# A change to a kernel

A Trainium2 kernel in raw Bass. Each change is traced through the code before it is run; then its result is given, and at the end why.

## The inputs

From the reference program:

~~~python
D_MODEL = 1024
BATCH = 1
SEQ = 256
DEPTH = 1
EPS = 1e-6
CHUNK = 128
SSD_INNER = D_MODEL
SSD_HEADDIM = 64
SSD_HEADS = SSD_INNER // SSD_HEADDIM
SSD_GROUPS = 2
SSD_STATE = 128
SSD_CONV = 4
SSD_CONV_DIM = SSD_INNER + 2 * SSD_GROUPS * SSD_STATE
LRU_WIDTH = D_MODEL
LRU_BLOCKS = 4
LRU_BLOCK = LRU_WIDTH // LRU_BLOCKS
LRU_CONV = 4
LRU_C = 8.0
RET_HEADS = 4
RET_QK_DIM = D_MODEL // (2 * RET_HEADS)
RET_V_DIM = D_MODEL // RET_HEADS
RET_WIDTH = RET_HEADS * RET_V_DIM
ROPE_BASE = 10000.0
FFN_DIM = 3 * D_MODEL
FFN_CONV = 3
N_BRANCHES = 3
IN_SPLITS = (SSD_INNER, SSD_CONV_DIM, SSD_HEADS, LRU_WIDTH, LRU_WIDTH,
             RET_HEADS * RET_QK_DIM, RET_HEADS * RET_QK_DIM, RET_WIDTH, RET_WIDTH,
             N_BRANCHES * D_MODEL)
IN_PROJ_DIM = sum(IN_SPLITS)
DEPTH_2 = 2
CTX_LEN = 256
GRID_W = 64
CONV_W = D_MODEL // 4
CONV_K = 31
MLSTM_DH = 64
MLSTM_W = D_MODEL // 4
MLSTM_HEADS = MLSTM_W // MLSTM_DH
MLSTM_CHUNK = 64
DIFF_DH = 64
Q_BLOCK = 128
def setup_inputs(seed=0):
    out = dict(first_inputs(seed))
    for name, value in second_inputs(seed + 1).items():
        if name != "x":
            out[name + "_2"] = value
    return out
def setup_inputs(seed=0):
    import zlib
    import numpy as np
    out = dict(_drawn_inputs(seed))
    spreads = {}
    factors = {'ssd_conv_b': 3.247,
     'ssd_norm': 4.365,
     'lru_b_a': 8.0,
     'lru_b_i': 8.0,
     'norm_ffn': 3.254,
     'ffn_conv_b': 4.229,
     'norm1_g_2': 5.349,
     'norm2_g_2': 4.538,
     'conv_b_2': 7.593,
     'conv_ln_g_2': 8.0,
     'conv_ln_b_2': 8.0,
     'mlstm_norm_g_2': 8.0,
     'diff_norm_g_2': 7.104,
     'final_g_2': 2.966}
    for name, (base, spread) in spreads.items():
        noise = np.random.default_rng([zlib.crc32(name.encode()), seed]).standard_normal(out[name].shape)
        drawn = base * np.exp(spread * noise) if base else spread * noise
        out[name] = jnp.asarray(drawn.astype(out[name].dtype))
    for name, factor in factors.items():
        out[name] = (out[name] * factor).astype(out[name].dtype)
    return out
~~~

## The kernel

This version passes the check below. Parts that the changes do not touch are left out, as marked.

~~~python
import math
from contextlib import ExitStack
import numpy as np
import concourse.bass as bass
from concourse import mybir
F32 = mybir.dt.float32
F32R = mybir.dt.float32r
U32 = mybir.dt.uint32
ALU = mybir.AluOpType
ACT = mybir.ActivationFunctionType
AX = mybir.AxisListType
P = 128
D = 1024
KT = D // P
T = 256
# ... lines 16 to 24 left out
ML_H, ML_D = 4, 64
# ... lines 26 to 29 left out
def small_columns():
    cols = {}
    at = 0
    def add(name, n):
        nonlocal at
        cols[name] = (at, n)
        at += n
    for name, n in (("norm_mix", 8), ("ssd_conv_w", 48), ("ssd_conv_b", 12), ("ssd_norm", 8), ("ssd_d", 8),
                    ("lru_conv_w", 32), ("lru_conv_b", 8), ("lru_b_a", 8), ("lru_b_i", 8), ("lru_lambda", 8),
                    ("norm_ffn", 8), ("ffn_conv_w", 72), ("ffn_conv_b", 24), ("norm_final", 8), ("final_g", 8),
                    ("cond", 16), ("dt_bias", 1), ("a_log", 1)):
        add(name, n)
    for l in range(LAYERS):
        for name, n in (("ada_b", 48), ("norm1", 8), ("norm2", 8), ("conv_w", 2 * CONV_K), ("conv_b", 2),
                        ("ln_g", 2), ("ln_b", 2), ("gate_b", 1), ("ml_norm", 1), ("df_norm", 1)):
            add(f"{name}{l}", n)
    return cols, at
SMALL, N_SMALL = small_columns()
def const_columns():
    cols = {}
    at = 0
    for name, n in (("ident", P), ("iota", P), ("iota16", 16), ("gather", 24)):
        cols[name] = (at, n)
# ... lines 53 to 61 stand in the diff
N_TABLE = 3072 + RET_H * 384
def shape_tables():
# ... lines 64 to 70 stand in the diff
    i = np.arange(P)
    put(c, CONST, "ident", np.eye(P, dtype=f))
    put(c, CONST, "iota", np.tile(i.astype(f), (P, 1)))
    rot = np.zeros((P, P), f)
    rot[i[1::2], i[0::2]] = -1.0
    rot[i[0::2], i[1::2]] = 1.0
    put(m, MIX, "rot", rot)
    tri = (i[None, :] >= i[:, None]).astype(f)
# ... lines 79 to 88 stand in the diff
    sel = np.zeros((SSD_H, SSD_H, P), f)
    for h in range(SSD_H):
        sel[h, h] = 1.0
    put(t, TABLE, "sel", sel)
    inv = (f(1.0) / (f(10000.0) ** np.linspace(0.0, 1.0, 64, dtype=f))).astype(f)
    ang = (np.arange(T, dtype=f)[:, None] * inv[None]).astype(f).T
    cos, sin = np.repeat(np.cos(ang), 2, 0), np.repeat(np.sin(ang), 2, 0)
    k_scale = f(P ** -0.5)
    put(t, TABLE, "ret_cos", cos)
    put(t, TABLE, "ret_sin", sin)
    put(t, TABLE, "retk_cos", cos * k_scale)
    put(t, TABLE, "retk_sin", sin * k_scale)
    gamma = np.log(1.0 - np.exp2(-5.0 - np.arange(RET_H)))
    s, l = i[:, None], np.arange(T)[None]
    full = np.stack([np.where(l >= s, np.exp(np.maximum(l - s, 0) * g), 0.0) for g in gamma], 1)
# ... lines 104 to 108 left out
    return {"consts": c, "mix_tables": m, "tables": t, "axial": rope.astype(f).reshape(P, 2 * T)}
# ... lines 110 to 117 left out
class Space:
    def __init__(self, tensor, size):
        self.tensor, self.size, self.at = tensor, size, 0
    def take(self, *shape):
        n = int(np.prod(shape))
        assert self.at + n <= self.size, (self.at, n, self.size)
        ap = self.tensor[:, self.at:self.at + n]
        self.at += n
        if len(shape) == 2:
            return ap.rearrange("p (a b) -> p a b", b=shape[1])
        if len(shape) == 3:
            return ap.rearrange("p (a b c) -> p a b c", b=shape[1], c=shape[2])
        return ap
def linker(eng, sem):
    n = [0]
    def link(ins):
        n[0] += 1
        ins.then_inc(sem, 1)
        eng.wait_ge(sem, n[0])
    return link
def build(nc, x, smalls, consts, mix_tables, tables, axial, w_in1, w_lru, w_br, w_o1, w_f1, w_f2, ada, w_in2,
          w_out2, w_q2, keys2, peer_u, peer_v, lam, out):
    ctx = ExitStack()
    with ctx:
        def sb(name, shape):
            return ctx.enter_context(nc.sbuf_tensor(name, shape, F32))
        def pair_of(name, shape):
            at = (nc.sbuf_base + 31) // 32 * 32
            return sb(name, shape), nc.alloc_sbuf_tensor_at(name + "_r", shape, F32R, offset=at)
# ... lines 147 to 158 left out
        arena_at = (nc.sbuf_base + 31) // 32 * 32
        arena = sb("arena", [P, n_arena])
        bank = [ctx.enter_context(nc.psum_tensor(f"bank{i}", [P, 512], F32)) for i in range(8)]
# ... lines 162 to 169 left out
        def mx(name):
            o, n = MIX[name]
            return MT[:, o - mix_at:o - mix_at + n]
# ... lines 173 to 220 left out
        def high(act, n0, m, a_hi):
# ... lines 222 to 224 left out
            act.activation(ring_hi[:, m % NH, :], ring[:, (n0 + m) % NS, :], ACT.Copy).then_inc(a_hi, 1)
        def low(eng, n0, m, a_hi, lows, pre=0):
            slot = (n0 + m) % NS
            eng.wait_ge(a_hi, m + 1 - pre)
            eng.tensor_tensor(ring_lo[:, slot, :], ring[:, slot, :], ring_hi[:, m % NH, :].bitcast(F32),
                              ALU.subtract).then_inc(lows, 1)
# ... lines 231 to 256 left out
        A = Space(arena, n_arena)
        x_in = ctx.enter_context(nc.semaphore("x_in"))
        smalls_in = ctx.enter_context(nc.semaphore("smalls_in"))
        tables_in = ctx.enter_context(nc.semaphore("first_tables_in"))
# ... lines 261 to 271 left out
        def part_high(act, gain, kt, made):
            act.activation(h_hi(kt), xl(kt), ACT.Copy, scale=gain(kt)).then_inc(made, 1)
        def part_low(dve, gain, kt, highs, made):
            dve.wait_ge(highs, kt + 1)
            dve.scalar_tensor_tensor(h_lo(kt), xl(kt), gain(kt), h_hi(kt).bitcast(F32), ALU.mult,
                                     ALU.subtract).then_inc(made, 1)
# ... lines 278 to 284 left out
        MT, mix_at = A.take(512), 0
# ... lines 286 to 302 left out
        mixer_mark = A.at
# ... lines 304 to 325 left out
        kinds += [(ACT.Copy, q_ret, i) for i in range(4)] + [(ACT.Copy, k_ret, i) for i in range(4)]
        kinds += [(ACT.Copy, v_ret, i) for i in range(8)] + [(ACT.Silu, z_gate, i) for i in range(8)]
# ... lines 328 to 346 left out
        pieces += [(MT[:, :], mix_tables[:, 0:512])]
        gain = column("norm_mix")
        side_ready = [ctx.enter_context(nc.semaphore(f"side_ready{i}")) for i in range(NSIDE)]
        with Phase("x_hi", "x_lo", "first_lo", "squares", "sums", "a_root", "by_act", "by_dve", "scaled", "a_chain", "v_chain",
                   "dt_soft", "a_hi", "p_lo", "side_done", "v_pad", "a_cond", "kept", "turned", "v_mods", "v_dt", "a_xbc",
                   "small_t", "v_small", "xs_t", "v_xs", "cb_ps", "v_cb", "bc_ps", "v_seg", "a_exp",
                   "v_m", "y_ps", "v_y", "v_yz", "a_ysq", "ysum", "a_yroot",
                   "v_yn", "rot_ps", "v_rot", "rotated", "vt_ps", "a_vt", "sc_ps", "v_sc", "r_ps",
# ... lines 355 to 358 left out
                small_t, v_small, xs_t, v_xs, cb_ps, v_cb, bc_ps, v_seg, a_exp, v_m, y_ps,
                v_y, v_yz, a_ysq, ysum, a_yroot, v_yn, rot_ps, v_rot, rotated, vt_ps, a_vt,
                sc_ps, v_sc, r_ps, a_y, a_sq, norm_ps, v_inv, a_rroot, v_retn, a_sp, v_sp, gates_ps,
# ... lines 362 to 366 left out
            def _(sp):
# ... lines 368 to 375 left out
                for b in range(NB):
                    stream(sp, b + 1)
                    if 1 <= b <= len(pieces):
                        dst, src = pieces[b - 1]
                        sp.dma_start(dst, src).then_inc(tables_in, 16)
# ... lines 381 to 386 left out
                sp.wait_ge(tables_in, 16 * len(pieces))
            @block.tensor
            def _(pe):
# ... lines 390 to 414 left out
                def turn_small():
                    pe.wait_ge(tables_in, 16 * len(pieces))
# ... lines 417 to 435 left out
                def broadcast(h):
# ... lines 437 to 439 left out
                    pe.matmul(bank[4][:, 0:T], table("sel")[0:SSD_H, h * P:(h + 1) * P], acsT,
                              start=True, stop=True).then_inc(bc_ps, 1)
# ... lines 442 to 453 left out
                def rotate(n):
# ... lines 455 to 459 left out
                    pe.matmul(bank[4][:, 0:T], mx("rot"), qk[n][0], start=True, stop=True).then_inc(rot_ps, 1)
# ... lines 461 to 471 left out
                def scores(h):
# ... lines 473 to 478 left out
                    pe.matmul(bank[5][:, T:384], k_ret[:, h, P:T], q_ret[:, h, P:T], start=True, stop=True).then_inc(sc_ps, 1)
# ... lines 480 to 591 left out
            def _(dve):
# ... lines 593 to 607 left out
                def scale(b, rows=P):
                    dve.wait_ge(blocks_done, n0 + b + 1)
                    ps = bank[b % 3][0:rows, 0:T]
                    return dve.tensor_tensor(ps, ps, rs[0:rows], ALU.mult)
# ... lines 612 to 648 left out
                def mask(g):
                    dve.wait_ge(cb_ps, g + 1)
                    dve.tensor_tensor(cb[:, g, :], bank[5 + g][:, 0:384], mx("causal"), ALU.mult).then_inc(v_cb, 1)
                def segment(h):
                    dve.wait_ge(bc_ps, h + 1)
# ... lines 654 to 681 left out
                def decay(h):
                    dve.wait_ge(sc_ps, h + 1)
# ... lines 684 to 791 left out
            def _(act):
# ... lines 793 to 795 left out
                act.activation(eps[:, 6:7], ones[:, 0:1], ACT.Copy)
# ... lines 797 to 813 left out
                def extras(b):
# ... lines 815 to 831 left out
                    if 39 <= b < 43:
                        p = b - 39
                        act.wait_ge(vt_ps, p + 1)
                        act.activation(v_tok[:, :, 2 * p * P:2 * (p + 1) * P].rearrange("p t (e c) -> p e t c", e=2),
                                       bank[5 + p % 2][:, :].rearrange("p (e t c) -> p e t c", e=2, t=TT),
                                       ACT.Copy).then_inc(a_vt, 1)
# ... lines 838 to 840 left out
                    if 45 <= b < 49:
                        h = b - 45
                        act.wait_ge(r_ps, h + 1)
                        act.activation(y_ret[:, 2 * h:2 * h + 2, :],
                                       bank[6][:, :].rearrange("p (t c) -> p t c", t=2), ACT.Copy).then_inc(a_y, 1)
# ... lines 846 to 895 left out
        def residual(n, rhs, gain=None, streams=(1,), parts=None, norm=None):
# ... lines 897 to 899 left out
            mark = A.at
# ... lines 901 to 955 left out
            A.at = mark
        def output_both(mix, sq, rs, mod):
            n0 = used[0]
            steps = [(s, d) for s in range(2) for d in range(KT)]
            with Phase("by_dve", "c_sq", "c_sum", "c_root", "c_chain", "c_normed", "c_high", "first_hi", "first_lo",
# ... lines 961 to 989 left out
                def _(dve):
# ... lines 991 to 995 left out
                    for i, (s, d) in enumerate(steps):
# ... lines 997 to 1008 left out
                        if 11 <= i < 15:
                            for kt in (2 * i - 22, 2 * i - 21):
                                dve.wait_ge(c_high, kt + 1)
                                dve.scalar_tensor_tensor(H_r[:, kt, 0, :], H[:, kt, 0, :], mod[:, 24 + kt, 0:1],
                                                         H_r[:, kt, 1, :].bitcast(F32), ALU.add, ALU.subtract)
# ... lines 1014 to 1021 left out
        A.at = mixer_mark
# ... lines 1023 to 1027 left out
        XH = nc.alloc_sbuf_tensor_at("h_high", [P, 2, KT, T], F32R, offset=arena_at + 4 * 2 * T)
        A.at = 2 * T + 2 * KT * T
# ... lines 1030 to 1096 left out
        with Phase("lam_in", "by_dve", "v_chain", "v_lam", "a_lam", "v_scale", "a_scale", "c_sq", "c_sum", "c_root", "c_normed",
# ... lines 1098 to 1155 left out
            def _(dve):
# ... lines 1157 to 1172 left out
                for l in range(LAYERS):
                    nl = lambda_of(l)
                    link(dve.tensor_tensor(nl, lam2[:, l, 1:2], lam2[:, l, 0:1], ALU.subtract))
                    link(dve.tensor_scalar(nl, nl, -lambda_init(l), None, ALU.add))
                for d in range(KT):
# ... lines 1178 to 1186 left out
                    if 4 <= d < 6:
                        for kt in range(4 * d - 16, 4 * d - 12):
                            dve.wait_ge(c_high, kt + 1)
                            dve.scalar_tensor_tensor(h_hi(kt), H[:, kt, 0, :], MODS[:, 0, kt, 0:1],
                                                     XH[:, 0, kt, :].bitcast(F32), ALU.add, ALU.subtract)
                    if d == KT - 2:
                        for m in range(NH):
                            low(dve, n0 + 24, m, first_hi, first_lo)
        used[0] += 24
        for l in range(LAYERS):
            last = l == LAYERS - 1
            lam_init = lambda_init(l)
            streams = (1,) if last else (0, 1)
            t0 = T if last else 0
            A.at = 0
            mod = MODS[:, l, :, :]
            nlam = lambda_of(l)
            layer_mark = A.at
            A.at = layer_mark
# ... lines 1206 to 1211 stand in the diff
            acc, csq, crs, u_sig = mix[:, 0:2, :], mix[:, 2:4, :], mix[:, 4, :], mix[:, 5:7, :]
            tmp = mix[:, 7, :].rearrange("p (a b) -> p a b", a=2)
            u_pad = A.take(2, 2, T + CONV_K - 1)
            mq, mk, mo = (A.take(2, 2 * T) for _ in range(3))
            fresh = A.take(2, 2 * T)
            g_tmp = A.take(2 * T)
# ... lines 1218 to 1223 stand in the diff
            v_aug = A.take(4, ML_H, ML_D + 1)
            dv_tok = A.take(4, 4 * P)
            ax_t = A.take(2, T)
            E = A.take(2, 2, 2 * T)
            fg, Lt, on = (E.rearrange("p a b c -> p (a b c)")[0:rows, i * 2 * T:(i + 1) * 2 * T] for i in range(3))
            htmp = A.take(4, ML_D)
            stats = A.take(2, 8)
            rec = A.take(2, 4)
            ms = A.take(32)
            dg = A.take(1)
            wb = A.take(2, 4, 2 * T)
            pT = A.take(2, 2 * T)
            yd = A.take(4, 4 * P)
            hs = A.take(4, ML_H, ML_D)
            d_sq = u_sig
# ... lines 1239 to 1244 left out
            def at(name, i):
# ... lines 1246 to 1248 left out
            def first_of(b):
                return t0 if names[b][0] in ("sig", "glu", "mo", "mq", "dq") else 0
# ... lines 1251 to 1254 left out
            tiles = list(range(t0 // P, 4))
# ... lines 1256 to 1280 left out
            def valued(s):
                return sum((h > 0 and k < 2) + (h == ML_H) for j, x in enumerate(head_slots) if x <= s for h, k in (divmod(j, 4),))
# ... lines 1283 to 1285 left out
            def spans(d, st):
                if d == 0:
                    r = [(max(st * P, t0), 2 * T)]
                elif st >= 2:
                    r = [(T, (st + 1) * P)]
                elif last:
                    r = [(T, 2 * T)]
                else:
                    r = [(0, 2 * T)] if st == 1 else [(0, P), (T, 2 * T)]
                return r
            def sources(d, tt):
                if d == 0:
                    return list(range(tt + 1))
                return list(range(tt, 2)) if tt < 2 else [0, 1] + list(range(tt, 4))
            n0 = used[0]
# ... lines 1301 to 1319 stand in the diff
                    pool.memset(Mx, 0.0)
                    pool.memset(on, 1.0).then_inc(padded, 1)
                    pool.memset(u_pad, 0.0).then_inc(padded, 1)
                    pool.memset(v_aug, 1.0).then_inc(padded, 1)
                    w = sm(f"conv_w{l}")
                    y = acc[:, 1, t0:].rearrange("p (s t) -> p s t", t=T)
                    part = g_tmp[:, t0:].rearrange("p (s t) -> p s t", t=T)
                    def tap(k):
                        src = u_pad[:, 1, streams[0]:, k:k + T]
                        if k == 0:
                            pool.wait_ge(by_dve, 3)
                            pool.tensor_scalar(y, src, w[:, 1:2], sm(f"conv_b{l}")[:, 1:2], ALU.mult, ALU.add).then_inc(p_tap, 1)
                        else:
                            if k > 1:
                                pool.wait_ge(p_tap, 2 * k - 1)
                            pool.tensor_scalar(part, src, w[:, 2 * k + 1:2 * k + 2], None, ALU.mult).then_inc(p_tap, 1)
                            pool.wait_ge(p_tap, 2 * k)
                            pool.tensor_tensor(y, y, part, ALU.add).then_inc(p_tap, 1)
# ... lines 1338 to 1347 left out
                def _(pe):
                    def evacuated(b):
                        pe.wait_ge(by_act if evac[b] == "act" else by_dve, evac[:b + 1].count(evac[b]))
                    def turn_state():
                        pe.wait_ge(v_state, 1)
                        for tt in range(4):
                            pe.transpose(bank[4][:, tt * rows:(tt + 1) * rows], ig[:, tt * P:(tt + 1) * P],
                                         ident[0:rows, 0:rows])
                        pe.wait_ge(a_en, 1)
                        for tt in range(4):
                            mm = pe.transpose(bank[4][:, (4 + tt) * rows:(5 + tt) * rows], En[:, tt * P:(tt + 1) * P],
                                              ident[0:rows, 0:rows])
                        mm.then_inc(tok_ps, 1)
                    def turn_values(s):
                        b = at(*turn_at[s])
                        pe.wait_ge(by_act, act_of(b))
                        if turned_by(s) > 1:
                            pe.wait_ge(a_vt, turned_by(s) - 1)
                        if any(x < s for x in share_slots):
                            pe.wait_ge(a_pt, sum(x < s for x in share_slots))
                        for tt in range(4):
# ... lines 1369 to 1375 stand in the diff
                        for e, x in enumerate(qk(h)):
                            mm = pe.matmul(bank[5][:, e * T:(e + 1) * T], mx("rot"), x, start=True, stop=True)
                        mm.then_inc(rot_ps, 1)
                    def step(b, s, kt):
                        k = slice(kt * P, (kt + 1) * P)
                        o, hi, lo = bank[b][:, s * T:(s + 1) * T], ring_hi[:, b, k], ring_lo[:, (n0 + b) % NS, k]
                        pe.matmul(o, hi, XH[:, s, kt, :], start=(kt == 0), stop=False)
                        pe.matmul(o, hi, H_r[:, kt, s, :], start=False, stop=False)
                        return pe.matmul(o, lo, XH[:, s, kt, :], start=False, stop=(kt == KT - 1))
                    def half_block(b, half):
                        a = first_of(b)
                        o = bank[bank_of(b)][:, a:].rearrange("p (s t) -> p s t", t=T)
                        hi, lo = ring_hi[:, b % NH, :], ring_lo[:, (n0 + b) % NS, :]
                        for kt in range(4 * half, 4 * half + 4):
                            k = slice(kt * P, (kt + 1) * P)
                            pe.matmul(o, hi[:, k], XH[:, a // T:, kt, :], start=(kt == 0), stop=False)
                            pe.matmul(o, hi[:, k], H_r[:, kt, a // T:, :], start=False, stop=False)
                            mm = pe.matmul(o, lo[:, k], XH[:, a // T:, kt, :], start=False, stop=(kt == KT - 1))
                        if half:
                            mm.then_inc(blocks_done, 1)
                    def broadcast(h, d):
# ... lines 1397 to 1406 stand in the diff
                            pe.wait_ge(by_act, max(act_of(at("mk", h // 2)), act_of(at("mq", h // 2))))
                        if st < 2:
                            pe.wait_ge(v_z, 8 * h + 4 + 4 * st)
                        else:
                            pe.wait_ge(v_w, 8 * h + 2 * st - 2)
                        pe.matmul(bank[2 + st % 2][:, t0:], mk[r, h // 2, st * P:(st + 1) * P], mq[r, h // 2, t0:],
                                  start=True, stop=True).then_inc(sc_ps, 1)
                    def values(h, d, s):
                        pe.wait_ge(v_w, 8 * h + 8)
                        if h or d:
                            pe.wait_ge(v_h, 2 * h + d)
                        else:
                            pe.wait_ge(v_tok, 1)
                        if attended(s):
                            pe.wait_ge(v_o, attended(s))
# ... lines 1422 to 1427 left out
                        mm.then_inc(pv_ps, 1)
                    def head(h, k, s):
                        if h and k < 2:
                            values(h - 1, k, s)
                        if h == ML_H:
# ... lines 1433 to 1456 left out
                    def attend(n):
# ... lines 1458 to 1462 left out
                        if valued(attend_slots[n]):
                            pe.wait_ge(v_h, valued(attend_slots[n]))
                        nk = keys_of(n) // P
                        for k in range(nk):
                            mm = pe.matmul(bank[4][:, 384:512], pT[:, n % 2, k * P:(k + 1) * P], dv_tok[:, k, h * P:(h + 1) * P],
                                           start=(k == 0), stop=(k == nk - 1))
                        mm.then_inc(o_ps, 1)
                    def mean_of(dst, x, sem, ready):
                        for i in range(2):
                            if ready is not None:
                                pe.wait_ge(ready, i + 1)
                            mm = pe.matmul(dst, ones[:, :], x[:, i, t0:], start=(i == 0), stop=(i == 1))
                        mm.then_inc(sem, 1)
                    def between(s):
                        if s == conv_at[0]:
# ... lines 1478 to 1480 left out
                            mean_of(bank[bank_of(nb - 2)][:, t0:], acc, mean_ps, None)
                        if s == conv_at[1]:
                            pe.wait_ge(v_cent, 2)
                            mean_of(bank[bank_of(nb - 2)][:, t0:], csq, var_ps, a_csq)
# ... lines 1485 to 1521 left out
                    pe.wait_ge(v_hn, 1)
                    for b in range(2):
# ... lines 1524 to 1526 left out
                        mm.then_inc(ht_ps, 1)
# ... lines 1528 to 1531 left out
                    mm.then_inc(ht_ps, 1)
                @block.scalar
                def _(act):
                    link = linker(act, a_chain)
                    def keep_values(s):
                        name, i = turn_at[s]
                        act.wait_ge(vt_ps, turned_by(s))
                        if name == "mv":
                            act.wait_ge(padded, 3)
                            act.activation(v_aug[:, :, 2 * i:2 * i + 2, 0:ML_D],
                                           bank[7][:, :].rearrange("p (t h e) -> p t h e", t=4, h=2), ACT.Copy).then_inc(a_vt, 1)
                        else:
                            act.activation(dv_tok[:, :, i * P:(i + 1) * P],
                                           bank[7][:, :].rearrange("p (t c) -> p t c", t=4), ACT.Copy).then_inc(a_vt, 1)
                    def evacuate(b):
# ... lines 1547 to 1556 left out
                        act.activation(dst, bank[bank_of(b)][:, a:], ACT.Sigmoid if name == "sig" else ACT.Copy,
                                       scale=ML_D ** -0.5 if name == "mk" else 1.0).then_inc(by_act, 1)
                    def decays(h, d):
                        for st in range(4):
                            act.wait_ge(v_z, 8 * h + 4 * d + st + 1)
                            for lo, hi in spans(d, st):
                                w = act.activation(wb[:, d, st, lo:hi], wb[:, d, st, lo:hi], ACT.Exp, scale=-1.0)
                            w.then_inc(a_w, 1)
# ... lines 1565 to 1573 left out
                    def keep_weights(n):
# ... lines 1575 to 1578 left out
                        act.activation(pT[:, n % 2, 0:nk], bank[7][:, 0:nk], ACT.Copy).then_inc(a_pt, 1)
# ... lines 1580 to 1586 left out
                    def between(s):
                        if s == conv_at[0] + 1:
                            for i in range(2):
                                act.wait_ge(v_cent, i + 1)
                                act.activation(csq[:, i, t0:], acc[:, i, t0:], ACT.Square, scale=T ** -0.5).then_inc(a_csq, 1)
                        if s == root_at:
                            act.wait_ge(var_ps, 1)
                            act.activation(crs[:, t0:], bank[bank_of(nb - 2)][:, t0:], ACT.Sqrt, bias=eps[:, 0:1]).then_inc(a_root, 1)
                            act.wait_ge(by_act, act_of(nb - 1))
                            act.activation(mo[:, :, t0:], mo[:, :, t0:], ACT.Sigmoid).then_inc(a_mo, 1)
                        if s in turn_at:
                            keep_values(s)
                        for h, k in heads_at(s):
                            if h < ML_H and k < 2:
# ... lines 1601 to 1607 left out
                        if s == root_at + 2:
                            act.wait_ge(v_mean, 1)
                            act.activation(ms[:, 4 * tiles[0]:16], ms[:, 4 * tiles[0]:16], ACT.Sqrt).then_inc(a_mean, 1)
                    act.activation(NR[:, 0:T], bank[4][:, 0:T], ACT.Sqrt, bias=lat_eps).then_inc(n_root, 1)
                    if not last:
                        act.activation(NR[:, T:], bank[6][:, 0:T], ACT.Sqrt, bias=eps[:, 0:1])
                    for kt in range(KT):
                        act.wait_ge(n_normed, kt + 1)
                        act.activation(XH[:, 1, kt, :], hl(kt), ACT.Identity, bias=mod[:, kt, 1:2]).then_inc(n_high, 1)
                    for b in range(nb):
                        if b >= NH:
                            between(2 * b)
                        if evac[b] == "act":
                            evacuate(b)
                        if b + NH < nb:
                            high(act, n0, b + NH, a_hi)
                        if b == 0:
                            act.wait_ge(by_dve, 1)
                            link(act.activation(Lt, fg, ACT.Abs))
                            link(act.activation(Lt, Lt, ACT.Exp, scale=-1.0))
# ... lines 1628 to 1633 stand in the diff
                    for s in range(2 * nb, slots):
                        between(s)
                    squares(N - 1)
                    act.wait_ge(v_dmean, 1)
                    act.activation(ms[:, 16 + 4 * tiles[0]:32], ms[:, 16 + 4 * tiles[0]:32], ACT.Sqrt).then_inc(a_dmean, 1)
                    for i in range(2):
                        act.wait_ge(v_norm, i + 1)
                        act.activation(mix[:, i, t0:], acc[:, i, t0:], ACT.Silu, bias=sm(f"ln_b{l}")[:, i:i + 1])
                    act.wait_ge(ht_ps, 3)
                    for h in range(2):
                        act.activation(mix[:, 4 + h, t0:], bank[4 + h][:, t0:], ACT.Copy, scale=dg)
                @block.vector
                def _(dve):
                    link = linker(dve, v_chain)
                    def part(kt):
                        dve.wait_ge(n_high, kt + 1)
                        dve.scalar_tensor_tensor(h_lo(kt), hl(kt), mod[:, kt, 1:2], XH[:, 1, kt, :].bitcast(F32),
                                                 ALU.add, ALU.subtract).then_inc(n_low, 1)
# ... lines 1652 to 1665 left out
                    link(dve.scalar_tensor_tensor(Lt, fg, 0.0, Lt, ALU.min, ALU.subtract))
# ... lines 1667 to 1673 left out
                    scans(Bt, (ALU.mult, ALU.add), on, Lt, 0.0)
                    link(dve.tensor_tensor(ig, ig, Bt, ALU.subtract))
                    scans(Mx, (ALU.max, ALU.max), ig, ig, 0.0)
                    dve.tensor_tensor(En, Bt, Mx, ALU.add).then_inc(v_state, 1)
                    dve.wait_ge(padded, 2)
                    for i in range(2):
                        glu = at("glu", i)
                        dve.wait_ge(by_act, act_of(at("sig", i)))
                        dve.wait_ge(blocks_done, n0 + glu + 1)
                        dve.tensor_tensor(u_pad[:, i, streams[0]:, CONV_K // 2:CONV_K // 2 + T],
                                          bank[bank_of(glu)][:, t0:].rearrange("p (s t) -> p s t", t=T),
                                          u_sig[:, i, t0:].rearrange("p (s t) -> p s t", t=T), ALU.mult).then_inc(by_dve, 1)
                    dve.wait_ge(by_dve, 3)
                    w = sm(f"conv_w{l}")
                    y = acc[:, 0, t0:].rearrange("p (s t) -> p s t", t=T)
                    def tap(k):
                        src = u_pad[:, 0, streams[0]:, k:k + T]
                        if k == 0:
                            dve.tensor_scalar(y, src, w[:, 0:1], sm(f"conv_b{l}")[:, 0:1], ALU.mult, ALU.add).then_inc(v_tap, 1)
                        else:
                            dve.wait_ge(v_tap, k)
                            dve.scalar_tensor_tensor(y, src, w[:, 2 * k:2 * k + 1], y, ALU.mult, ALU.add).then_inc(v_tap, 1)
                    def keep_tokens():
# ... lines 1697 to 1702 stand in the diff
                        for e, x in enumerate(qk(h)):
                            dve.tensor_tensor(tmp[:, e, :], bank[5][:, e * T:(e + 1) * T], ax_t[:, 1, :], ALU.mult).then_inc(v_rot, 1)
                            link(dve.tensor_tensor(x, x, ax_t[:, 0, :], ALU.mult))
                            dve.wait_ge(v_rot, 2 * h + e + 1)
                            r = dve.tensor_tensor(x, x, tmp[:, e, :], ALU.add)
                        r.then_inc(roped, 1)
                    def exponents(h, d):
                        c = 32 * d + h
                        dve.wait_ge(bc_ps, 2 * h + d + 1)
                        if h:
                            dve.wait_ge(pv_ps, 2 * (h - 1) + d + 1)
                        for st in range(4):
                            a, b = st * P, (st + 1) * P
                            u = u_tok[:, st, c:c + 1]
                            for lo, hi in spans(d, st):
                                if lo <= a and b <= hi:
                                    w = dve.scalar_tensor_tensor(wb[:, d, st, a:b], bank[2 + d][:, a:b], u,
                                                                 mx("zanti" if d else "zcausal"), ALU.subtract, ALU.max)
# ... lines 1721 to 1723 left out
                                for x, y in rest:
                                    if x < y:
                                        w = dve.tensor_scalar(wb[:, d, st, x:y], bank[2 + d][:, x:y], u, 0.0, ALU.subtract, ALU.max)
                            w.then_inc(v_z, 1)
                    def weigh(h, st):
                        dve.wait_ge(sc_ps, 4 * h + st + 1)
                        for d in range(2):
                            dve.wait_ge(a_w, 8 * h + 4 * d + st + 1)
# ... lines 1732 to 1734 left out
                            w.then_inc(v_w, 1)
                    def finish(h, d):
                        c, a = 32 * d + h, tiles[0]
                        dve.wait_ge(pv_ps, 2 * h + d + 1)
# ... lines 1739 to 1744 left out
                        if d == 0:
                            dve.tensor_tensor(hs[:, a:4, h, :], ps[:, :, 0:ML_D], rb, ALU.mult).then_inc(v_h, 1)
                        else:
                            dve.tensor_tensor(htmp[:, a:4, :], ps[:, :, 0:ML_D], rb, ALU.mult).then_inc(v_h, 1)
                            dve.wait_ge(v_h, 2 * h + 2)
                            link(dve.tensor_tensor(hs[:, a:4, h, :], hs[:, a:4, h, :], htmp[:, a:4, :], ALU.add))
                            link(dve.tensor_tensor(htmp[:, a:4, :], hs[:, a:4, h, :], hs[:, a:4, h, :], ALU.mult))
                            link(dve.tensor_reduce(ms[:, 0:16].rearrange("p (t h) -> p t h", h=ML_H)[:, a:4, h],
                                                   htmp[:, a:4, :], AX.X, ALU.add))
                    def head(h, k):
                        if h and k < 2:
                            finish(h - 1, k)
                        if h == ML_H:
# ... lines 1758 to 1784 left out
                    def centre():
# ... lines 1786 to 1788 left out
                        for i in range(2):
                            dve.scalar_tensor_tensor(acc[:, i, t0:], bank[bank_of(nb - 2)][:, t0:], -1.0 / T, acc[:, i, t0:],
                                                     ALU.mult, ALU.add).then_inc(v_cent, 1)
                    def head_roots():
                        a = 4 * tiles[0]
                        link(dve.tensor_scalar(ms[:, a:16], ms[:, a:16], 1.0 / ML_D, EPS, ALU.mult, ALU.add))
                        dve.reciprocal(ms[:, a:16], ms[:, a:16]).then_inc(v_mean, 1)
                    def invert_root(half):
                        dve.wait_ge(a_root, 1)
                        n = (2 * T - t0) // 2
                        o = t0 + half * n
                        link(dve.reciprocal(crs[:, o:o + n], crs[:, o:o + n]))
                    def scale_conv():
                        for i in range(2):
                            dve.scalar_tensor_tensor(acc[:, i, t0:], acc[:, i, t0:], sm(f"ln_g{l}")[:, i:i + 1], crs[:, t0:],
                                                     ALU.mult, ALU.mult).then_inc(v_norm, 1)
                    def scale_heads():
                        a = tiles[0]
                        hv = hs[:, a:4, :, :].rearrange("p t h e -> p (t h) e")
                        dve.wait_ge(a_mean, 1)
                        dve.tensor_tensor(hv, hv, ms[:, 4 * a:16].unsqueeze(2).to_broadcast([P, 4 * tall, ML_D]),
                                          ALU.mult).then_inc(v_hn, 1)
# ... lines 1811 to 1846 left out
                    dve.reciprocal(dmean[:, 4 * a:16], dmean[:, 4 * a:16]).then_inc(v_dmean, 1)
                    dve.wait_ge(a_mo, 1)
                    for b in range(2):
                        dve.wait_ge(ht_ps, b + 1)
                        dve.scalar_tensor_tensor(mix[:, 2 + b, t0:], bank[2 + b][:, t0:], sm(f"ml_norm{l}"), mo[:, b, t0:],
                                                 ALU.mult, ALU.mult)
                    dve.wait_ge(a_dmean, 1)
# ... lines 1854 to 1857 left out
                    dve.wait_ge(ht_ps, 3)
                    for h in range(2, DF_H):
                        dve.tensor_scalar(mix[:, 4 + h, t0:], bank[4 + h][:, t0:], dg, None, ALU.mult)
            used[0] += nb
            A.at = mix_mark
            sq = A.take(KT, T)
            if last:
                residual(8, lambda kt: mix[:, kt, t0:], gain=lambda d, s: mod[:, 16 + d, s:s + 1], streams=streams,
# ... lines 1866 to 1868 left out
            A.at = layer_mark
            for s in streams:
                A.at = 0
# ... lines 1872 to 1883 left out
                S = A.take(NK, T)
                W_hi, W_lo = (nc.alloc_sbuf_tensor_at(f"w_{part}{l}{s}", [P, 4, T], F32R,
                                                      offset=arena_at + 4 * (A.at + i * 4 * T))
# ... lines 1887 to 1916 left out
                with Phase("keys_in", "by_q", "s_ps", "a_s", "v_read", "v_diff", "a_e", "v_found", "t_ps", "a_t",
                           "v_chain", "a_hi", "p_lo", "a_gelu", "v_col", "v_hot", "a_hot", "g_ps", "v_g", "a_rest", "v_late", "v_ulo", "v_lo", "a_whi",
                           "v_w", "e_sq", "e_sum", "e_root", "e_norm", "e_high", "e_chain", "n_root", "n_normed", "n_high", "n_low") as (
                        block, keys_in, by_q, s_ps, a_s, v_read, v_diff, a_e, v_found, t_ps, a_t,
                        v_chain, a_hi, p_lo, a_gelu, v_col, v_hot, a_hot, g_ps, v_g, a_rest, v_late, v_ulo, v_lo, a_whi, v_w,
# ... lines 1922 to 1930 left out
                    def _(pool):
                        def low(m, it=None):
                            pool.wait_ge(a_hi, turns(it, m + 1 - NH))
                            slot = (n0 + m) % NS
                            pool.tensor_tensor(ring_lo[:, slot, :], ring[:, slot, :], ring_hi[:, m % NH, :].bitcast(F32),
                                               ALU.subtract).then_inc(p_lo, 1)
# ... lines 1937 to 1942 left out
                    def _(pe):
# ... lines 1944 to 1985 left out
                        def down(c, it=None):
                            m = v0 + c
                            pe.wait_ge(v_lo, turns(it, c + 1))
                            pe.wait_ge(v_w, turns(it, c + 1))
# ... lines 1990 to 2060 left out
                    def _(act):
                        def high(m, it=None):
# ... lines 2063 to 2065 left out
                            act.activation(ring_hi[:, m % NH, :], ring[:, (n0 + m) % NS, :], ACT.Copy).then_inc(a_hi, 1)
                        def gelu(c, it=None):
                            act.wait_ge(blocks_done, turns(it, n0 + u0 + c + 1))
                            row = S[:, c, :] if it is None else S[:, bass.ds(it * 12 + c, 1), :].rearrange("p a t -> p (a t)")
                            act.activation(row, bank[4 + c % 4][:, 0:T], ACT.Gelu).then_inc(a_gelu, 1)
                            high(u0 + c + NH, it)
                        def keep_scores(n):
                            for b in range(4):
                                act.wait_ge(s_ps, 2 * n + b % 2 + 1)
                                act.activation(SC[n][:, 8 * (b % 2) + b // 2:8 * (b % 2) + 8:2, :],
                                               bank[b][:, :].rearrange("p (h n) -> p h n", h=4), ACT.Copy).then_inc(a_s, 1)
# ... lines 2077 to 2079 left out
                        def keep_found(n):
                            act.wait_ge(t_ps, n + 1)
                            act.activation(R[:, :, n * P:(n + 1) * P],
                                           bank[0][:, 0:256].rearrange("p (a b) -> p a b", a=2), ACT.Copy)
                            act.activation(wts[:, n * P:(n + 1) * P], bank[0][:, 256:384], ACT.Copy).then_inc(a_t, 1)
# ... lines 2085 to 2090 left out
                        for b in range(8):
                            act.wait_ge(blocks_done, n0 + b + 1)
                            act.activation(qT[:, b, :], bank[4 + b % 4][:, 0:T], ACT.Copy).then_inc(by_q, 1)
# ... lines 2094 to 2122 left out
                        def keep_rest(q):
                            act.wait_ge(v_g, q + 1)
                            f = first_row[q]
                            act.activation(S[:, f:, 4 * q:4 * q + 4],
                                           bank[q % 4][:, :].rearrange("p (t k) -> p k t", t=4)[:, f:, :],
                                           ACT.Copy).then_inc(a_rest, 1)
                        def weights(c, it=None):
# ... lines 2130 to 2132 left out
                            act.activation(W_hi[:, c % 4, :], w, ACT.Copy).then_inc(a_whi, 1)
# ... lines 2134 to 2175 left out
                    def _(dve):
# ... lines 2177 to 2199 left out
                        def part(kt):
                            dve.wait_ge(n_high, kt + 1)
                            dve.scalar_tensor_tensor(x_lo_[:, kt, :], H[:, kt, s, :], mod[:, 24 + kt, s:s + 1],
                                                     x_hi_[:, kt, :].bitcast(F32), ALU.add, ALU.subtract).then_inc(n_low, 1)
# ... lines 2204 to 2212 left out
                        for n in range(TT):
# ... lines 2214 to 2231 left out
                            dve.tensor_tensor(t, t, zsum[:, 1, :].unsqueeze(2).to_broadcast([P, PEER_H, TOPK]),
                                              ALU.subtract).then_inc(v_diff, 1)
# ... lines 2234 to 2268 left out
                        def low_up(c):
# ... lines 2270 to 2272 left out
                            dve.tensor_tensor(ring_lo[:, slot, :], ring[:, slot, :], ring_hi[:, m % NH, :].bitcast(F32),
                                              ALU.subtract).then_inc(v_ulo, 1)
                        def split(c, it=None):
# ... lines 2276 to 2279 left out
                            dve.tensor_tensor(W_lo[:, c % 4, :], w, W_hi[:, c % 4, :].bitcast(F32),
                                              ALU.subtract).then_inc(v_w, 1)
                        def low(c, it=None):
# ... lines 2283 to 2285 left out
                            dve.tensor_tensor(ring_lo[:, slot, :], ring[:, slot, :], ring_hi[:, m % NH, :].bitcast(F32),
                                              ALU.subtract).then_inc(v_lo, 1)
# ... lines 2288 to 2311 left out
                        def early_dve(k):
# ... lines 2313 to 2319 left out
                            if ahead and 18 <= k < 22:
                                for kt in (2 * k - 36, 2 * k - 35):
                                    dve.wait_ge(e_high, kt + 1)
                                    dve.scalar_tensor_tensor(e_lo[:, kt, :], H[:, kt, e, :], e_shift[:, kt, :],
                                                             e_hi[:, kt, :].bitcast(F32), ALU.add, ALU.subtract)
# ... lines 2325 to 2346 left out
                with Phase("a_y", "t_ps", "v_x", "first_hi", "first_lo", "y_squares") as (
# ... lines 2348 to 2352 left out
                    def _(act):
                        for c in range(2):
                            for t in range(TT):
                                act.activation(y_tok[:, t, c * 512:(c + 1) * 512], bank[2 * t + c][:, :],
                                               ACT.Copy).then_inc(a_y, 1)
# ... lines 2358 to 2387 left out
        A.at = 0
# ... lines 2389 to 2417 left out
def lay_out(i):
    z = np.zeros
# ... lines 2420 to 2457 left out
    for l in range(LAYERS):
# ... lines 2459 to 2469 left out
        for row, k in ((0, 0), (64, 1), (32, 2), (96, 3)):
            gb[row:row + 4, 0] = g[k]
            gw[:, row:row + 4] = mg[:, 4 * k:4 * k + 4]
# ... lines 2473 to 2490 left out
def kernel(**inputs):
# ... lines 2492 to 2499 left out
    build(nc, ap["x"], ap["smalls"], ap["consts"], ap["mix_tables"], ap["tables"], ap["axial"], ap["w_in1"], ap["w_lru"], ap["w_br"],
# ... lines 2501 to 2504 left out
~~~

## The check

Each version is built for the chip and then run in the instruction-level simulator with its race detector on. The run must end, and the outputs must be finite and agree with the reference within bounds. A version can fail by a data race, a semaphore race, a deadlock, NaN or inf, wrong values, a read of memory that it has not written, or a refusal by the build. The simulator fills memory that was never written with NaN and refuses most reads of bytes that still belong to an earlier tile. The race detector takes semaphore waits and drains, with what follows from them, as order. Queue order serves between TensorE's matmuls and transposes, except in the row-tile case below; on another engine it does not order a compute instruction's write after an earlier compute instruction's read, whatever the distance. It also counts as data races, when nothing orders them, two engines on one PSUM bank and 32-partition quadrant, reads included; two matmuls from different row tiles of one tiling mode into one bank and quadrant; and two Pool instructions in which different Q7 cores both read or both write the same 16 partitions, the cores being counted from each operand's start partition. A wait on an engine's compute instruction covers its earlier compute instructions. Most reads of SBUF or PSUM bytes last written under another tensor's name are refused, padding included.

## Change 1, to the kernel above

~~~diff
--- before.py
+++ after.py
@@ -53,9 +53,8 @@
         at += n
     return cols, at
 CONST, N_CONST = const_columns()
-MIX = {"causal": (0, 384), "rot": (384, P), "selm": (512, ML_H * P),
-       "zcausal": (512 + ML_H * P, P), "zanti": (640 + ML_H * P, P)}
-N_MIX = 768 + ML_H * P
+MIX = {"causal": (0, 384), "rot": (384, P), "zcausal": (512, P), "zanti": (640, P), "selm": (768, 2 * ML_H * P)}
+N_MIX = 768
 MIX_LATE = MIX["rot"][0]
 TABLE = {"sel": (0, SSD_H * P), "ret_cos": (2048, T), "ret_sin": (2304, T), "retk_cos": (2560, T),
          "retk_sin": (2816, T), "ret_mask": (3072, RET_H * 384)}
@@ -64,7 +63,7 @@
     f = np.float32
     c = np.zeros((P, N_CONST), f)
     t = np.zeros((P, N_TABLE), f)
-    m = np.zeros((P, N_MIX), f)
+    m = np.zeros((P, N_MIX + MIX['selm'][1]), f)
     def put(a, cols, name, v):
         o, n = cols[name]
         a[:v.shape[0], o:o + n] = v.reshape(v.shape[0], n)
@@ -79,10 +78,11 @@
     put(m, MIX, "causal", np.concatenate([tri, np.ones((P, P), f), tri], 1))
     put(m, MIX, "zcausal", (1.0 - tri) * f(1e4))
     put(m, MIX, "zanti", (i[None, :] > i[:, None]).astype(f) * f(1e4))
-    selm = np.zeros((36, ML_H, P), f)
+    selm = np.zeros((100, ML_H, 2, P), f)
     for r in range(ML_H):
-        selm[r, r] = 1.0
-        selm[32 + r, r] = 1.0
+        for row in (r, 64 + r):
+            selm[row, r, 0] = 1.0
+            selm[32 + row, r, 1] = 1.0
     put(m, MIX, "selm", selm)
     put(c, CONST, "iota16", np.tile(np.arange(16, dtype=f), (P, 1)))
     put(c, CONST, "gather", np.tile(np.eye(32, 24, dtype=f), (4, 1)))
@@ -1206,6 +1206,8 @@
             A.at = 2 * T
             XW = A.take(KT * 2 * T)
             lat_gain, lat_eps = (mod[:, 8:16, 1:2], eps[:, 0:1]) if last else (fold_gain.unsqueeze(2), eps[:, 3:4])
+            selm_r = nc.alloc_sbuf_tensor_at(f"selm_r{l}", [P, ML_H, 2, P], F32R, offset=arena_at + 4 * A.at)
+            A.take(2 * ML_H * P)
             MT, mix_at = A.take(N_MIX - MIX_LATE), MIX_LATE
             mix = A.take(8, 2 * T)
             mix_mark = A.at
@@ -1218,6 +1220,7 @@
             dq, dk = (A.take(4, 2 * T) for _ in range(2))
             ig = A.take(2 * T)[0:36]
             rows = 36
+            stack_r = nc.alloc_sbuf_tensor_at(f"stack_r{l}", [P, 2 * T], F32R, offset=arena_at + 4 * A.at)
             Bt, Mx, En = (A.take(2 * T)[0:rows] for _ in range(3))
             u_tok = A.take(4, rows)
             en_tok = A.take(4, rows)
@@ -1301,19 +1304,21 @@
             with Phase("by_act", "by_dve", "padded", "tables_in", "v_tap", "p_tap", "a_hi", "a_soft", "v_state", "a_en",
                        "tok_ps", "v_tok", "vt_ps", "a_vt", "rot_ps", "v_rot", "roped", "v_chain", "a_chain", "mean_ps",
                        "v_cent", "a_csq", "var_ps", "a_root", "v_norm", "n_root", "n_normed", "n_high", "n_low", "p_lo",
-                       "bc_ps", "sc_ps", "v_z", "a_w", "v_w", "pv_ps", "v_h", "v_hn", "ht_ps", "v_mean", "a_mean", "v_dmean", "a_dmean",
+                       "bc_ps", "sc_ps", "v_z", "a_w", "v_w", "pv_ps", "v_h", "v_hn", "ht_ps", "v_mean", "a_mean", "v_dmean", "a_dmean", "a_stack", "v_stack",
                        "ds_ps", "v_max", "a_exp", "v_p", "pt_ps", "a_pt", "o_ps", "v_o", "a_sq", "v_yn", "a_mo") as (
                     block, by_act, by_dve, padded, tables_in, v_tap, p_tap, a_hi, a_soft, v_state, a_en,
                     tok_ps, v_tok, vt_ps, a_vt, rot_ps, v_rot, roped, v_chain, a_chain, mean_ps,
                     v_cent, a_csq, var_ps, a_root, v_norm, n_root, n_normed, n_high, n_low, p_lo,
-                    bc_ps, sc_ps, v_z, a_w, v_w, pv_ps, v_h, v_hn, ht_ps, v_mean, a_mean, v_dmean, a_dmean,
+                    bc_ps, sc_ps, v_z, a_w, v_w, pv_ps, v_h, v_hn, ht_ps, v_mean, a_mean, v_dmean, a_dmean, a_stack, v_stack,
                     ds_ps, v_max, a_exp, v_p, pt_ps, a_pt, o_ps, v_o, a_sq, v_yn, a_mo):
                 @block.sync
                 def _(sp):
-                    sp.dma_start(MT, mix_tables[:, MIX_LATE:]).then_inc(tables_in, 16)
+                    sp.dma_start(MT, mix_tables[:, MIX_LATE:N_MIX]).then_inc(tables_in, 16)
+                    sel_at, sel_n = MIX["selm"]
+                    sp.dma_start(pT.rearrange("p a b -> p (a b)"), mix_tables[:, sel_at:sel_at + sel_n]).then_inc(tables_in, 16)
                     sp.dma_start(ax_t.rearrange("p a b -> p (a b)"), axial).then_inc(tables_in, 16)
                     stream(sp, nb)
-                    sp.wait_ge(tables_in, 32)
+                    sp.wait_ge(tables_in, 48)
                 @block.gpsimd
                 def _(pool):
                     pool.memset(Bt, 0.0)
@@ -1369,7 +1374,7 @@
                             mm = pe.transpose(bank[7][:, tt * P:(tt + 1) * P], fresh[:, fresh_of[b] % 2, tt * P:(tt + 1) * P], ident)
                         mm.then_inc(vt_ps, 1)
                     def rotate(h):
-                        pe.wait_ge(tables_in, 32)
+                        pe.wait_ge(tables_in, 48)
                         pe.wait_ge(by_act, max(act_of(at("dq", h)), act_of(at("dk", h))))
                         if h:
                             pe.wait_ge(a_exp, 2 * per_head * h)
@@ -1397,10 +1402,11 @@
                         if h:
                             pe.wait_ge(v_w, 8 * h - 2 + 2 * d)
                         else:
-                            pe.wait_ge(v_state, 1)
+                            pe.wait_ge(a_stack, 2)
+                            pe.wait_ge(v_stack, 1)
                             evacuated(2 + d)
-                        pe.matmul(bank[2 + d][:, t0:], mx("selm")[32 * d:32 * d + 4, h * P:(h + 1) * P],
-                                  Mx[32 * d:32 * d + 4, t0:], start=True, stop=True).then_inc(bc_ps, 1)
+                        pe.matmul(bank[2 + d][:, t0:], selm_r[0:100, h, d, :], stack_r[0:100, t0:],
+                                  start=True, stop=True).then_inc(bc_ps, 1)
                     def products(h, st):
                         r = slice((h % 2) * 64, (h % 2) * 64 + 64)
                         if st == 0:
@@ -1628,6 +1634,11 @@
                             act.activation(Lt, Lt, ACT.Ln, bias=1.0).then_inc(a_soft, 1)
                         if b == 5:
                             act.wait_ge(v_state, 1)
+                            act.wait_ge(tables_in, 48)
+                            link(act.activation(stack_r[32:64, :], pT[32:64, 0, :], ACT.Copy))
+                            act.activation(stack_r[0:rows, :], Mx, ACT.Copy).then_inc(a_stack, 1)
+                            act.activation(selm_r.rearrange("p a b c -> p (a b c)")[0:100],
+                                           pT.rearrange("p a b -> p (a b)")[0:100], ACT.Copy).then_inc(a_stack, 1)
                             act.activation(En, En, ACT.Exp, scale=-1.0).then_inc(a_en, 1)
                         if b >= NH:
                             between(2 * b + 1)
@@ -1697,6 +1708,8 @@
                         dve.wait_ge(tok_ps, 1)
                         dve.tensor_copy(u_tok.rearrange("p a b -> p (a b)"), bank[4][:, 0:4 * rows])
                         link(dve.tensor_copy(en_tok.rearrange("p a b -> p (a b)"), bank[4][:, 4 * rows:8 * rows]))
+                        dve.wait_ge(a_stack, 1)
+                        dve.tensor_tensor(stack_r[64:100, :], Mx, stack_r[0:rows, :].bitcast(F32), ALU.subtract).then_inc(v_stack, 1)
                         dve.memset(rec, 0.0).then_inc(v_tok, 1)
                     def rope(h):
                         dve.wait_ge(rot_ps, h + 1)
~~~

### Trace

1. The diff in order.
 - MIX: "selm" moves to columns 768..1792, zcausal to 512, zanti to 640; `N_MIX` becomes 768.
 - The `m` table is widened to 768 + 1024 = 1792 columns.
 - `selm` becomes [100, 4, 2, 128].
 - Per layer: new F32R `selm_r` (1024 columns), smaller `MT`, and F32R `stack_r` placed over `Bt`.
 - New semaphores `a_stack` and `v_stack`.
 - SP: one more DMA, into `pT`; the total on `tables_in` becomes 48. `rotate` waits 48.
 - PE: `broadcast` uses `selm_r`/`stack_r` with K=100 and new waits.
 - ACT at b == 5: three copies. DVE in `keep_tokens`: one subtract.

2. Table shapes. `put` reshapes selm to (100, 1024), and the MIX entry is (768, 2*4*128 = 1024), so the slice 768:1792 fits `m` exactly. The mixer still takes columns 0:512, which hold causal (0..384) and rot (384..512). In the layer, `MT` has 768 - 384 = 384 columns: rot 0:128, zcausal 128:256, zanti 256:384. All three fit.

3. Does the DMA into `pT` match the copy? `pT` is `A.take(2, 2*T)` = 1024 columns over 128 partitions. The source is `mix_tables[:, 768:1792]`, 1024 columns. `selm_r` is [P, 4, 2, 128], 1024 flattened, in the same (head, direction, column) order as the host array. The index `selm_r[0:100, h, d, :]` picks the right block.

4. Selector values. For h = 0, d = 0, ones stand at rows 0 and 64. For h = 0, d = 1, at rows 32 and 96. For h = 3, d = 1, at rows 35 and 99, inside 100. The stack holds the high part in rows 0..35 and the low part in rows 64..99, so row 99 is `Mx` row 35 minus its high part. The sum is high plus low of the wanted row.

5. Unselected rows must be finite, since 0 times NaN is NaN. Rows 0..35 come from `Mx`, which `pool.memset(Mx, 0.0)` fills whole. Rows 64..99 are its difference. Rows 36..63 come from `stack_r[32:64] <- pT[32:64, 0, :]`. In that source, rows 32..33 do carry ones (heads 0 and 1, direction 1). Do those ones survive? `link` waits for this copy, then `stack_r[0:rows]` with rows = 36 overwrites 32..35. Rows 36..63 are zero in the table. Every row 0..99 is written under the name `stack_r`.

6. `Bt` aliasing. `stack_r` has offset arena_at + 4*A.at taken just before `Bt`, 512 columns, exactly `Bt`'s. The last printed reader of `Bt` is `dve.tensor_tensor(En, Bt, Mx, ALU.add).then_inc(v_state, 1)`. ACT waits `v_state` 1 before writing the stack. That wait also covers the earlier DVE reads and the Pool memset those reads waited for. No later printed line reads `Bt`. Some layer lines are left out; no use of it is assumed there.

7. `selm_r` placement: A.at = 512, XW takes 4096, so `selm_r` begins at 4608, past XH, and `A.take(1024)` reserves it. Its byte offset keeps 32-byte steps; `stack_r` follows multiples of 8 floats as well (u_pad is 1144 floats, 4576 bytes = 143*32). Arena growth is 1024 - 512 = 512 floats, 2 KiB per partition; `n_arena` is in left-out lines, so the total cannot be formed.

8. ACT reads `pT` after `wait_ge(tables_in, 48)`. Three DMAs post 16 each, so 48 is reached only when all have landed, as the Trainium skill's DMA page asks of the full count. All three are issued before `stream`, so the wait needs nothing from ACT. The final SP wait of 48 and `rotate`'s 48 agree.

9. `pT` is later written by ACT in `keep_weights`, `act.activation(pT[:, n % 2, 0:nk], bank[7]...)`. Is that write ordered after ACT's selm copy? Queue order is not enough. The probabilities being transposed depend on ACT's exponentials, counted by `a_exp`; those need q and k blocks and stand later than b == 5 if attention follows state setup. The chain a_exp, v_p, pt_ps back to ACT would cover the copy. The exact slots and the wait lines are left out, but PE's `a_stack` 2 is a second path wherever heads precede attention.

10. DVE subtract. It waits `a_stack` 1, which follows `v_state`, so the `Mx` scans are finished and visible. ACT's write of rows 0..35 is finished. Both SBUF inputs start at partition 0, so the mixed-quadrant hazard of the Trainium skill's VectorE page does not arise. Output starts at 64 with 36 rows, fitting 64..127. `.bitcast(F32)` on the F32R high part is the form `low` uses. Writing F32R is a declared operand conversion, so the matmul sees operands produced in its dtype.

11. ACT's own neighbours. `link` was used twice at b == 0; its third count is 3, met by the copy itself. The `stack_r[0:rows]` copy and the `selm_r` copy have disjoint destinations and only read `Mx` and `pT`. `En` exponentiation follows, on other bytes. The selm copy covers partitions 0..99, all loaded by the DMA.

12. PE waits. The removed `v_state` wait is implied by `a_stack` 2. `v_stack` 1 covers rows 64..99. The table wait is also implied, and DVE's reads of zcausal follow through `bc_ps`. Heads 1..3 reread the same unchanged operands after the first wait.

13. Can PE hang on `v_stack`? It needs DVE in `keep_tokens`, which needs `tok_ps` from `turn_state`, which needs `v_state` and `a_en`. `a_en` now comes after the two stack copies, which need only `v_state` and tables. A hang needs `broadcast(0)` ahead of `turn_state` on PE, or DVE held before `keep_tokens` by something that comes only behind `broadcast(0)` on PE, such as `bc_ps`. `exponents` reads `u_tok`, written in `keep_tokens`, so DVE has the right order. The PE call sites are left out; nothing printed shows the bad order.

14. Banks and tiles. Output is still `bank[2 + d][:, t0:]`, 512 or 256 columns, one bank. `evacuated(2 + d)` remains. `products` writes these banks after `v_z`, so DVE's reading of the broadcast stands between the two. K=100 against K=64 is ordered by those waits.

15. Precision: the high part is rounded to F32R and the low part carries the remainder, with exact selectors 0 and 1. The sum is near fp32, as in the kernel's other split matmuls.

16. Weighing. No certain fault appears. The riskiest new access is PE's read of `stack_r[0:100]` over `Bt`'s bytes; `pe.wait_ge(a_stack, 2)` with `pe.wait_ge(v_stack, 1)` closes it. Residual risk lies in the unseen arena total and the unseen PE position of `turn_state`. The forecast is a pass.

Verdict before the run: it passes the check (chance of passing: 79 in 100).

### Result

The version passed the check.

## Why change 1 passed

A near version read memory that it had not written, or went out of bounds:

~~~text
RuntimeError: Attempt to read data for sbuf tensor selm_r0_7960 (id: 21) accessed memory that's potentially conflicting with
  - arena (line 144, 
~~~

From that version to this one (the hunks that bear on the fault; 2 others are left out):

~~~diff
--- before.py
+++ after.py
@@ -54,7 +54,6 @@
     return cols, at
 CONST, N_CONST = const_columns()
-MIX = {"causal": (0, 384), "rot": (384, P), "selm": (512, 2 * ML_H * P),
-       "zcausal": (512 + 2 * ML_H * P, P), "zanti": (640 + 2 * ML_H * P, P)}
-N_MIX = 768 + 2 * ML_H * P
+MIX = {"causal": (0, 384), "rot": (384, P), "zcausal": (512, P), "zanti": (640, P), "selm": (768, 2 * ML_H * P)}
+N_MIX = 768
 MIX_LATE = MIX["rot"][0]
 TABLE = {"sel": (0, SSD_H * P), "ret_cos": (2048, T), "ret_sin": (2304, T), "retk_cos": (2560, T),
@@ -1208,6 +1207,6 @@
             XW = A.take(KT * 2 * T)
             lat_gain, lat_eps = (mod[:, 8:16, 1:2], eps[:, 0:1]) if last else (fold_gain.unsqueeze(2), eps[:, 3:4])
-            selm_r = nc.alloc_sbuf_tensor_at(f"selm_r{l}", [P, ML_H, 2, P], F32R,
-                                             offset=arena_at + 4 * (A.at + MIX["selm"][0] - MIX_LATE))
+            selm_r = nc.alloc_sbuf_tensor_at(f"selm_r{l}", [P, ML_H, 2, P], F32R, offset=arena_at + 4 * A.at)
+            A.take(2 * ML_H * P)
             MT, mix_at = A.take(N_MIX - MIX_LATE), MIX_LATE
             mix = A.take(8, 2 * T)
@@ -1223,6 +1222,5 @@
             rows = 36
             stack_r = nc.alloc_sbuf_tensor_at(f"stack_r{l}", [P, 2 * T], F32R, offset=arena_at + 4 * A.at)
-            Bt_all, Mx, En = (A.take(2 * T) for _ in range(3))
-            Bt, Mx, En = Bt_all[0:rows], Mx[0:rows], En[0:rows]
+            Bt, Mx, En = (A.take(2 * T)[0:rows] for _ in range(3))
             u_tok = A.take(4, rows)
             en_tok = A.take(4, rows)
@@ -1316,11 +1314,13 @@
                 @block.sync
                 def _(sp):
-                    sp.dma_start(MT, mix_tables[:, MIX_LATE:]).then_inc(tables_in, 16)
+                    sp.dma_start(MT, mix_tables[:, MIX_LATE:N_MIX]).then_inc(tables_in, 16)
+                    sel_at, sel_n = MIX["selm"]
+                    sp.dma_start(pT.rearrange("p a b -> p (a b)"), mix_tables[:, sel_at:sel_at + sel_n]).then_inc(tables_in, 16)
                     sp.dma_start(ax_t.rearrange("p a b -> p (a b)"), axial).then_inc(tables_in, 16)
                     stream(sp, nb)
-                    sp.wait_ge(tables_in, 32)
+                    sp.wait_ge(tables_in, 48)
                 @block.gpsimd
                 def _(pool):
-                    pool.memset(Bt_all, 0.0)
+                    pool.memset(Bt, 0.0)
                     pool.memset(Mx, 0.0)
                     pool.memset(on, 1.0).then_inc(padded, 1)
@@ -1403,5 +1403,5 @@
                             pe.wait_ge(v_w, 8 * h - 2 + 2 * d)
                         else:
-                            pe.wait_ge(tables_in, 32)
+                            pe.wait_ge(a_stack, 2)
                             pe.wait_ge(v_stack, 1)
                             evacuated(2 + d)
@@ -1635,5 +1635,9 @@
                         if b == 5:
                             act.wait_ge(v_state, 1)
+                            act.wait_ge(tables_in, 48)
+                            link(act.activation(stack_r[32:64, :], pT[32:64, 0, :], ACT.Copy))
                             act.activation(stack_r[0:rows, :], Mx, ACT.Copy).then_inc(a_stack, 1)
+                            act.activation(selm_r.rearrange("p a b c -> p (a b c)")[0:100],
+                                           pT.rearrange("p a b -> p (a b)")[0:100], ACT.Copy).then_inc(a_stack, 1)
                             act.activation(En, En, ACT.Exp, scale=-1.0).then_inc(a_en, 1)
                         if b >= NH:
~~~

The easiest break is PE's read of operands under new tensor names placed at arena offsets: `selm_r[0:100, h, d, :]` and `stack_r[0:100, t0:]`. The check's rule, which also decides the near version's case, is that most reads of bytes last written under another tensor's name are refused.

In the near version `selm_r` lay over the selm columns of `MT`, and only `sp.dma_start(MT, mix_tables[:, MIX_LATE:])` filled them, under the arena's name. PE waited `tables_in` 32, so the data was there, but the name was wrong. The message says so: reading `selm_r0_7960` conflicts with `arena`.

Here `A.take(2 * ML_H * P)` gives `selm_r` its own bytes. The DMA lands in `pT`, and ACT writes `selm_r` by a Copy of 100 partitions, counted as `a_stack` 2, which PE awaits.

The near version's rows 36..63 of the stack were likewise likely to be refused: `pool.memset(Bt_all, 0.0)` wrote them under the arena's name. The message does not reach them, so that is not run. Now `link(act.activation(stack_r[32:64, :], pT[32:64, 0, :], ACT.Copy))` writes them as `stack_r` with table zeros, and the 36-row copy then replaces rows 32..35.

On a chip. No chip run of this version is shown, and a pass in the simulator leaves that open.

The trace in hindsight. The forecast was right. Step 5 decided most: it followed all rows 0..99 of the stack to writers "under the name `stack_r`". For `selm_r`, steps 3 and 11 find the ACT copy that fills 100 partitions but never state that its name matters, and step 16 ranks only the `Bt` overlay as riskiest, closed by its waits. Recounted: 4608, 1144 floats = 4576 bytes, and a growth of 1024 - 512 = 512 floats all hold. Steps 6, 7, 9 and 13 rested on left-out lines: later uses of `Bt`, `n_arena`, the slots before `keep_weights`, and the place of `turn_state` on PE. The pass settles these for the simulator run.

To carry over. When a matmul operand becomes a second-named F32R tensor over arena bytes, list every row it reads, zero-weighted ones included, and find a write under that very name; a DMA or memset through the arena name does not satisfy this check.
